# A change to a kernel

A Trainium2 kernel in raw Bass. Each change is traced through the code before it is run; then its result is given, and at the end why.

## The inputs

From the reference program:

~~~python
D_MODEL = 1024
BATCH = 1
SEQ = 256
DEPTH = 2
PLE_DIM = 256
ROPE_THETA = 500000.0
NORM_EPS = 1e-6
Q_BLOCK = 128
DA_HEADS = 4
DA_DQK = 64
DA_DV = 2 * DA_DQK
DA_ROT = DA_DQK // 4
SSD_HEADS = 8
SSD_HEADDIM = 64
SSD_DINNER = SSD_HEADS * SSD_HEADDIM
SSD_GROUPS = 2
SSD_DSTATE = 128
SSD_CONV = 4
SSD_CHUNK = 128
SSD_CONV_DIM = SSD_DINNER + 2 * SSD_GROUPS * SSD_DSTATE
GLA_HEADS = 4
GLA_DK = 64
GLA_DV = 128
GLA_GATE_RANK = 16
GLA_GATE_NORMALIZER = 16.0
GLA_CHUNK = 64
DA_WIDTH = DA_HEADS * DA_DV
GLA_WIDTH = GLA_HEADS * GLA_DV
MIX_WIDTH = DA_WIDTH + SSD_DINNER + GLA_WIDTH
D_FF = -(-8 * D_MODEL // (3 * 256)) * 256
IN_SIZES = (
    DA_HEADS * 2 * DA_DQK,
    DA_HEADS * 2 * DA_DQK,
    DA_WIDTH,
    SSD_DINNER,
    SSD_CONV_DIM,
    SSD_HEADS,
    GLA_HEADS * GLA_DK,
    GLA_HEADS * GLA_DK,
    GLA_WIDTH,
    GLA_WIDTH,
    GLA_GATE_RANK,
)
IN_COLS = sum(IN_SIZES)
IN_SPLITS = tuple(int(v) for v in np.cumsum(IN_SIZES)[:-1])
GRID_W = 64
def setup_inputs(seed=0):
    out = dict(first_inputs(seed))
    for name, value in second_inputs(seed + 1).items():
        if name != "x":
            out[name + "_2"] = value
    return out
def setup_inputs(seed=0):
    import zlib
    import numpy as np
    out = dict(_drawn_inputs(seed))
    spreads = {}
    factors = {'da_q_norm': 5.827,
     'da_k_norm': 5.687,
     'da_lambda_q1': 3.985,
     'da_lambda_k2': 3.571,
     'da_sub_norm': 5.723,
     'ssd_conv_b': 2.929,
     'ssd_norm': 4.286,
     'gla_b_gate': 8.0,
     'gla_norm': 7.376,
     'ffn_norm': 3.332,
     'mla_qa_norm_2': 28.653,
     'ada_b_2': 8.0,
     'norm_pre_2': 3.695,
     'norm_post_2': 7.349,
     'hg_o_norm_2': 8.0,
     'mla_kva_norm_2': 8.0}
    for name, (base, spread) in spreads.items():
        noise = np.random.default_rng([zlib.crc32(name.encode()), seed]).standard_normal(out[name].shape)
        drawn = base * np.exp(spread * noise) if base else spread * noise
        out[name] = __import__('jax').numpy.asarray(drawn.astype(out[name].dtype))
    for name, factor in factors.items():
        out[name] = (out[name] * factor).astype(out[name].dtype)
    return out
~~~

## The kernel

This version passes the check below. Parts that the changes do not touch are left out, as marked.

~~~python
import math
from contextlib import ExitStack
import numpy as np
import concourse.bass as bass
from concourse import mybir
P = 128
D = 1024
S = 256
CTX = 256
DEPTH = 2
EPS = 1e-6
NT = S // P
KC = D // P
PLE = 256
DA_H, DQK, DV = 4, 64, 128
# ... lines 16 to 24 left out
NH = DI // P
PE_D = 64
QR, KVR = D // 4, D // 8
MLA_SCALE = (128 + 64) ** -0.5
# ... lines 29 to 35 stand in the diff
    for name, n in CONST_COLS.items():
        where[name] = (at, at + n)
        at += n
    return where, at
def constants():
    where, width = const_slices()
    c = np.zeros((P, width), np.float32)
    def put(name, value):
        a, b = where[name]
        c[:, a:b] = value
    k, q = np.arange(P)[:, None], np.arange(P)[None, :]
    put("ident", k == q)
    put("upper", k <= q)
# ... lines 49 to 54 stand in the diff
    tok = np.arange(S)
    inv = np.float32(10000.0) ** (-np.arange(0, 32, 2, dtype=np.float32) / np.float32(32))
    ang = np.concatenate([(tok // 64).astype(np.float32)[:, None] * inv,
# ... lines 58 to 62 left out
    for lev in range(NLEV):
# ... lines 64 to 67 left out
class Turns:
# ... lines 69 to 74 left out
    def buf(self, name):
        p = self.at[name] % 2
        return self.area[:, p * 1024:(p + 1) * 1024]
    def wait_free(self, eng, name, i=0):
        k = self.at[name]
        eng.wait_ge(self.free[k % 2], i * (self.n // 2) + k // 2 + 1)
    def wait_filled(self, eng, name, i=0):
        eng.wait_ge(self.filled, i * self.n + (self.start + self.at[name] + 1))
    def wait_filled_before(self, eng, name, i=0):
        eng.wait_ge(self.filled, i * self.n + (self.start - self.n + self.at[name] + 1))
    def done(self, ins):
        ins.then_inc(self.filled, 1)
    def release(self, ins, name):
        ins.then_inc(self.free[self.at[name] % 2], 1)
class Ring:
# ... lines 90 to 97 left out
    def slot(self, name):
        return self.slots[:, self.at[name] % self.r, :]
    def wait_free(self, eng, name, i=0):
        k, f = self.at[name], len(self.free)
        eng.wait_ge(self.free[k % f], i * (self.n // f) + k // f + 1)
    def all_free(self, eng, i=0):
# ... lines 104 to 107 left out
    def wait_ready(self, eng, name, i=0):
# ... lines 109 to 111 left out
    def used(self, ins, name=None):
        ins.then_inc(self.free[self.at[name] % len(self.free) if name else 0], 1)
class Split:
    def __init__(self, high, low, high_ready, low_ready, free, pieces, turns, ends):
        self.high, self.low, self.high_ready, self.low_ready, self.free = high, low, high_ready, low_ready, free
        self.names = [n for n, _ in pieces]
        self.at = {n: k for k, n in enumerate(self.names)}
        self.by = dict(pieces)
        self.n, self.r = len(pieces), high.shape[1]
        assert self.n % self.r == 0
        self.turn = {n: sum(e == self.by[n] for _, e in pieces[:k + 1]) for k, (n, _) in enumerate(pieces)}
        self.per = {e: sum(e == x for _, x in pieces) for e in low_ready}
        self.turns, self.ends = turns, ends
        self.counted = [n for n in self.names if n not in ends]
        assert all(n in ends or n in self.counted[-self.r:] for n in self.names[-self.r:])
    def hi(self, name):
        return self.high[:, self.at[name] % self.r, :]
    def lo(self, name):
        return self.low[:, self.at[name] % self.r, :]
    def wait_free(self, eng, name, i=0):
        k = self.at[name] - self.r
        last = self.names[k]
        if last in self.ends:
            (self.turns.wait_filled if k >= 0 else self.turns.wait_filled_before)(eng, self.ends[last], i)
        else:
            eng.wait_ge(self.free, i * len(self.counted) + (self.counted.index(last) + 1 + (self.r if k >= 0 else self.r - len(self.counted))))
    def high_done(self, ins):
        ins.then_inc(self.high_ready, 1)
    def wait_high(self, eng, name, i=0):
        eng.wait_ge(self.high_ready, i * self.n + self.at[name] + 1)
    def low_done(self, ins, name):
        ins.then_inc(self.low_ready[self.by[name]], 1)
    def wait_low(self, eng, name, i=0):
        eng.wait_ge(self.low_ready[self.by[name]], i * self.per[self.by[name]] + self.turn[name])
    def used(self, ins, name):
        assert name in self.counted
        ins.then_inc(self.free, 1)
def program(nc, d, out):
    f32, f32r, i32 = mybir.dt.float32, mybir.dt.float32r, mybir.dt.int32
    ALU, ACT, AX = mybir.AluOpType, mybir.ActivationFunctionType, mybir.AxisListType
    V, A, T, G = nc.vector, nc.scalar, nc.tensor, nc.gpsimd
    ctx = ExitStack()
    with ctx:
        def sb(name, cols, dt=f32):
            return ctx.enter_context(nc.sbuf_tensor(name, [P, cols], dt))
        sems = {}
        def sem(name):
            if name not in sems:
                sems[name] = ctx.enter_context(nc.semaphore(name))
            return sems[name]
        where, n_const = const_slices()
        cst = sb("cst", n_const)
        C = {n: cst[:, a:b] for n, (a, b) in where.items()}
        ident, upper, ones = C["ident"], C["upper"], C["ones"]
# ... lines 166 to 177 stand in the diff
        def float32r_views(parts):
            cuts = {0, work.shape[1]}
# ... lines 180 to 191 left out
        pm = ctx.enter_context(nc.psum_tensor("pm", [P, 2048], f32))
# ... lines 193 to 195 left out
            def take(self, n):
                self.at += n
                assert self.at <= self.tile.shape[1], self.at
                return self.tile[:, self.at - n:self.at]
        bp = Bump(prm)
        p_qkg, p_lam, p_sub = bp.take(2 * DQK), bp.take(4 * DQK), bp.take(DV)
        p_ssdn, p_glan = bp.take(512), bp.take(GLA_V)
        p_dtb, p_alog, p_dskip = bp.take(8), bp.take(8), bp.take(8)
        p_attn, p_ffn = bp.take(KC), bp.take(KC)
        p_convw, p_convb, p_bgate = bp.take(32), bp.take(8), bp.take(2)
# ... lines 206 to 216 stand in the diff
        xn, aT = w.take(2048), w.take(2048)
        gu = w.take(FC * S)
# ... lines 219 to 221 left out
        dav = w.take(1024)
        sz_at = w.at
# ... lines 224 to 230 stand in the diff
        pT = w.take(NT * PLE)
# ... lines 232 to 237 stand in the diff
        qk_jt = qk.rearrange("p (t j n) -> p t j n", t=NT, j=2)
        pp, psig = mix[:, 0:2048], mix[:, 2048:3072]
# ... lines 240 to 264 left out
        class Event:
            def __init__(self, name, n=1, start=0):
                self.sem, self.n, self.start = sem(name), n, start
            def wait(self, eng, i, k=None):
                eng.wait_ge(self.sem, i * self.n + ((self.n if k is None else k) + self.start))
            def set(self, ins):
                ins.then_inc(self.sem, 1)
# ... lines 272 to 304 left out
        M = Turns(pm, sem("mixer_psum_filled"), [sem("mixer_psum_free0"), sem("mixer_psum_free1")],
                  ["norm0a", "norm0b", "small", "qT", "kT", "gate", "xsT", "score0", "bcum", "score1", "cumb0", "cumb1", "cb", "score2",
                   "state", "kendT", "mod0", "gla_att", "attT0", "modT0", "gla_st0", "gla_st1", "attT1", "pv", "mod1", "ydiag", "yoff", "modT1",
                   "mod2", "gla_out", "mix0", "modT2", "mod3", "mix1", "modT3", "mix2", "norm1a", "norm1b", "hT_a", "hT_b"])
# ... lines 309 to 336 left out
        cols = lambda name, i: d[name][i].rearrange("(c p) -> p c", p=P)
        def rows(name, i):
            return d[name][i].rearrange("(o n) -> o n", o=1).to_broadcast([P, d[name].shape[1]])
        TOK = CTX + S
        TT = TOK // P
        GH = 2
        NG = NH // GH
        J = GH * TT
# ... lines 345 to 347 left out
        oT = w2.take(NH * TOK)
# ... lines 349 to 352 left out
        running = (set0[:, 0:4096], ring[:, 3 * 4096:])
        decays = (set0[:, 4096:], raw[:, 8 * 1024:])
        QB, KF, KB, QF = range(4)
        DB, DF = range(2)
        array = lambda ap, k: ap[:, k * 1024:(k + 1) * 1024]
        k_both, z_in = raw3[:, 4, :], raw3[:, 5, :]
# ... lines 359 to 366 left out
        def halves_of(b, first, second, lev, at=0, width=1024):
            pair = running[b]
            h, base = 1 << lev, pair.offset + first * 1024 + at
            return bass.AP(pair.tensor, base, [list(pair.ap[0]), [2 * h, width // (2 * h)], [(second - first) * 1024 + h, 2], [1, h]])
        k_level = prm[:, 512:1536]
# ... lines 372 to 378 left out
        thousands = lambda ap: ap.rearrange("p (s n) -> p s n", n=1024)
        w3 = Bump(work)
# ... lines 381 to 386 left out
        vv = w3.take(TT * DI)
        vv3 = q3(vv, TT)
        qpe = w3.take(NT * NH * PE_D)
# ... lines 390 to 396 stand in the diff
        rt = vv[:, 6144:8192]
# ... lines 398 to 403 stand in the diff
        HG_ORDER = ("gf", "gb", "q", "v", "z")
        HG_PIECES = ("gf0", "gf1", "gb0", "gb1", "q0", "q1", "v0", "v1", "z0", "z1")
        pair_pieces = [f"{n}_{b}" for b in range(2) for n in HG_PIECES]
        HW = Ring(thousands(oT[:, 6 * 1024:]), [sem(f"hg_weights_ready{k}") for k in range(2)], [sem("hg_slot_free")], [(n, 1) for n in pair_pieces])
# ... lines 408 to 417 stand in the diff
        MGEMM = Turns(pg, sem("mla_gemm_filled"), [sem("mla_gemm_free0"), sem("mla_gemm_free1")],
                      ["y0a", "y0b", "y1a", "y1b", "qkv_c", "qkv_l"] + [f"z{k}" for k in range(4)]
                      + ["qn0", "qn1", "qp0", "qn2", "qn3", "qp1"] + [f"kn{k}" for k in range(8)] + [f"v{k}" for k in range(8)]
# ... lines 421 to 427 stand in the diff
        h_q, h_g, h_v, h_z = Event("hg_q_in"), Event("hg_gates_in", 2), Event("hg_v_in"), Event("hg_z_in")
        h_den, h_f, h_ks = Event("hg_denominators", 2), Event("hg_forget_gates"), Event("hg_k_summed")
# ... lines 430 to 435 stand in the diff
        m_qkv, m_qn, m_z = sem("qkv_in"), sem("latents_normed"), sem("mla_z_in")
        m_aT, m_kT = sem("qaT_in"), sem("kva_kpe_in")
        m_qp, m_qpr, m_qpT, m_kn, m_vv = sem("qpe_in"), sem("qpe_roped"), sem("qpeT_in"), sem("heads_in"), sem("mla_v_in")
        m_mx, m_p, m_pn, m_pT, m_o = sem("score_max"), sem("score_exp"), sem("probs_ready"), sem("probsT_in"), sem("mla_out")
        m_yfs, m_fin = sem("y_final_squares"), sem("out_ready")
# ... lines 441 to 450 stand in the diff
            sp.sem_inc(HS.free, HS.r)
            sp.sem_inc(HGEMM.filled, HGEMM.start)
# ... lines 453 to 456 left out
            GEMM.wait_filled(sp, "pleg1", DEPTH - 1)
            with sp.Fori(0, NG // 2) as n:
                for b in range(2):
                    for name in HG_PIECES:
                        which, half = hg_order[name[:-1]], int(name[-1])
                        HW.wait_free(sp, f"{name}_{b}", n)
                        sp.sem_inc(steps_apart, 1)
                        rows, cols_ = (slice(4 * half, 4 * half + 4), slice(0, 256)) if name[0] in "vz" else (slice(0, KC), slice(P * half, P * half + P))
                        dst = HW.slot(f"{name}_{b}").rearrange("p (c n) -> p c n", n=256 if name[0] in "vz" else P)
                        HW.loaded(sp.dma_start(dst, hg_w[which, n * 2 + b, :, rows, cols_]), f"{name}_{b}")
            HW.all_free(sp, NG // 2)
            HGEMM.wait_filled(sp, "z1", NG // 2 - 1)
            def piece(name, dst, src):
# ... lines 470 to 472 left out
            for n in range(2):
                if n == 1:
                    h_oT.wait(sp, NG - 1)
# ... lines 476 to 491 left out
            sp.dma_start(tok(out[0]), h3).then_inc(out_done, 16)
            sp.wait_ge(out_done, 16)
        def second_pool_early(pool):
            for i in range(DEPTH):
                pool.dma_start(p_pre[:, i * KC:(i + 1) * KC], cols("norm_pre_2", i)).then_inc(loaded_s2, 16)
                pool.dma_start(p_post[:, i * KC:(i + 1) * KC], cols("norm_post_2", i)).then_inc(loaded_s2, 16)
            pool.dma_start(p_qan, cols("mla_qa_norm_2", 0)).then_inc(loaded_s2, 16)
            pool.dma_start(p_kvan, cols("mla_kva_norm_2", 0)).then_inc(loaded_s2, 16)
        def second_pool(pool):
# ... lines 501 to 515 stand in the diff
            act.wait_ge(loaded_ctx, 16)
            for t in range(TT):
                src = xctx3[:, t, :] if t < NT else h3[:, t - NT, :]
# ... lines 519 to 521 left out
                if t == NT - 1:
                    act.wait_ge(e_h.sem, 3 * DEPTH + 1)
            def evac(n, b, name):
                dst, func, scale, event = dict(
                    q=(q_in(b), ACT.Silu, 1.0, h_q), v=(v_in(b), ACT.Copy, 1.0, h_v), z=(z_in, ACT.Silu, 1.0, h_z),
                    gf=(array(running[b], KF), ACT.Exp, -1.0, h_g), gb=(array(running[b], KB), ACT.Exp, -1.0, h_g))[name]
                HGEMM.wait_filled(act, f"{name}{b}", n)
                HGEMM.release(A.activation(dst, HGEMM.buf(f"{name}{b}"), func, scale=scale), f"{name}{b}")
                event.set(act.drain())
            def high(n, b, *names):
                for piece in names:
                    name = f"{piece}_{b}"
                    HW.wait_ready(act, name, n)
# ... lines 535 to 572 stand in the diff
                    HM.wait_filled(act, name, g)
                    HM.release(A.copy(hkendT[:, k * 768:(k + 1) * 768], HM.buf(name)[:, 0:768]), name)
                    h_keT.set(act.drain())
                if nxt:
# ... lines 577 to 587 stand in the diff
            evac(0, 0, "gf")
# ... lines 589 to 604 stand in the diff
                MM.release(A.copy(gtb[:, s * D:(s + 1) * D], MM.buf(f"gt{s}")), f"gt{s}")
                act.drain().then_inc(m_gtb, 1)
# ... lines 607 to 628 left out
            MM.wait_filled(act, "gt2")
# ... lines 630 to 634 left out
            MM.wait_filled(act, "kvpe")
# ... lines 636 to 681 left out
        def second_pe(pe):
            def mm(out_, lhsT, rhs, first=True, last=True):
                return T.matmul(out_, lhsT, rhs, start=first, stop=last)
            def tr(out_, in_):
                return T.transpose(out_, in_, ident)
# ... lines 687 to 702 left out
            def project(n, b, unit):
                name, half = HG_ORDER[unit // 2], unit % 2
                pieces = [f"{name}{k}_{b}" for k in range(2)]
                if half == 0:
                    HGEMM.wait_free(pe, f"{name}{b}", n)
                o_ = HGEMM.buf(f"{name}{b}")
                if name in ("v", "z"):
                    if half == 0:
                        for p_ in pieces:
                            HS.wait_low(pe, p_, n)
                    wt = [tuple(x.rearrange("p (c n) -> p c n", n=256) for x in (HS.hi(p_), HS.lo(p_))) for p_ in pieces]
# ... lines 714 to 717 left out
                else:
                    HS.wait_low(pe, pieces[half], n)
                    wt = [x.rearrange("p (c n) -> p c n", n=P) for x in (HS.hi(pieces[half]), HS.lo(pieces[half]))]
                    for c in range(KC):
                        last = triple(o_[:, half * 512:(half + 1) * 512], [x[:, c, :] for x in wt], hT_split[c], c == 0, c == KC - 1)
                if half:
# ... lines 724 to 737 stand in the diff
                h_q.wait(pe, n * 2 + b)
                turns.wait_free(pe, "diag", turn)
                for j in range(J):
                    cs = slice(j * P, (j + 1) * P)
                    last = mm(turns.buf("diag")[:, cs], k_both[:, cs], q_in(b)[:, cs])
                turns.done(last)
            def out_head(n, hd, tiles=range(TT)):
# ... lines 745 to 751 left out
                wt = MW.slot(name).rearrange("p (c n) -> p c n", c=KC)
                for t in tiles:
                    y_ = f"y{n}{'ab'[t // 2]}"
                    last = mm(MGEMM.buf(y_)[:, (t % 2) * 512:(t % 2 + 1) * 512], oT3[:, hd, t * P:(t + 1) * P], wt[:, c, :], hd == 0, hd == NH - 1)
                    if hd == NH - 1 and t % 2:
                        MGEMM.done(last)
# ... lines 758 to 764 stand in the diff
                    if nxt:
                        for unit in units:
                            project(*nxt, unit)
                    else:
                        for _ in range(heads):
# ... lines 770 to 779 stand in the diff
                    HM.wait_free(pe, name, g)
                    for c, t in enumerate(tiles):
                        for a in range(GH):
# ... lines 783 to 789 stand in the diff
                    HM.wait_free(pe, name, g)
                    for c, t in enumerate(tiles):
                        for a in range(GH):
# ... lines 793 to 797 left out
                else:
                    HM.wait_free(pe, "diag", g)
# ... lines 800 to 803 left out
                HM.wait_free(pe, "o", g)
                for t in range(TT):
                    for a in range(GH):
                        o_ = HM.buf("o")[:, (t * GH + a) * P:(t * GH + a + 1) * P]
                        cs = slice((a * TT + t) * P, (a * TT + t + 1) * P)
                        parts = [(maps[:, cs], v4[:, t, a, :])]
                        if t > 0:
                            parts.append((array(running[b], QF)[:, cs], states5[:, t - 1, 0, a, :]))
                        if t != 1:
                            parts.append((array(running[b], QB)[:, cs], states5[:, {0: 0, 3: 1, 2: 2}[t], 1, a, :]))
# ... lines 814 to 835 stand in the diff
                MM.wait_free(pe, name)
                for c in range(2):
                    last = mm(MM.buf(name)[:, c * 512:(c + 1) * 512], ones, dg[:, c * 512:(c + 1) * 512])
                MM.done(last)
            h_oT.wait(pe, NG - 1)
# ... lines 841 to 849 left out
            wt = MW.slot("qkv")[:, 0:KC * 448].rearrange("p (c n) -> p c n", c=KC)
# ... lines 851 to 859 left out
            MW.used(pe.drain())
            pe.wait_ge(m_gt, 3)
            spread("gt2")
            for k in range(4):
# ... lines 864 to 866 left out
                wt = MW.slot(name).rearrange("p (c n) -> p c n", c=KC)
# ... lines 868 to 871 left out
                MW.used(pe.drain())
            pe.wait_ge(m_qn, 1)
            MM.wait_free(pe, "qaT")
# ... lines 875 to 878 left out
            MM.wait_free(pe, "kvpe")
# ... lines 880 to 957 left out
            for k in range(4):
# ... lines 959 to 968 left out
                MW.used(pe.drain())
        def second_dve(dve):
            dve.wait_ge(loaded_s2, 16 * (2 * DEPTH + 2))
# ... lines 972 to 981 left out
            def stream_norm(xc_, dst, sq, sig, streams=range(2)):
                for s in streams:
                    dve.wait_ge(sq, s + 1)
# ... lines 985 to 992 left out
            def stream_in(names, i, sig, split=False, streams=range(2)):
                for a in (2 * s_ + f_ for s_ in streams for f_ in range(2)):
# ... lines 995 to 997 left out
                    for c in range(4):
                        k, cs = 4 * f + c, slice(s * S, (s + 1) * S)
                        dst = hT_split[k][0][:, cs] if split else hT3[:, k, cs]
                        last = V.tensor_scalar(dst, MM.buf(name)[:, c * S:(c + 1) * S], g1[:, 2 * k + m_:2 * k + m_ + 1],
                                               mods4[:, i, k, m_:m_ + 1], ALU.mult, ALU.add)
                    if split:
# ... lines 1004 to 1009 left out
                        for c in range(4):
                            hi, lo = (x[:, s * S:(s + 1) * S] for x in hT_split[4 * f + c])
                            last = V.tensor_tensor(lo, y_[:, c * S:(c + 1) * S], hi.bitcast(f32), ALU.subtract)
                        dve.drain()
# ... lines 1014 to 1023 stand in the diff
            maps3 = q3(maps, J)
            j3 = lambda ap: q3(ap, J)
# ... lines 1026 to 1037 left out
            def queries_in(n, b):
# ... lines 1039 to 1041 left out
                h_ops.set(dve.drain())
# ... lines 1043 to 1051 left out
                V.tensor_tensor(dec[:, :, :, 0, 0], dec[:, :, :, 0, 0], dec[:, :, :, 1, 0], ALU.mult)
                dve.drain()
            def keep(lev, turns, name, turn):
# ... lines 1055 to 1076 stand in the diff
                    V.tensor_copy(states5[:, 0, k, :, :], src[:, 0])
                    dve.drain()
# ... lines 1079 to 1085 left out
                    HM.release(last, name)
                h_S.set(dve.drain())
# ... lines 1088 to 1124 stand in the diff
                dve.drain().then_inc(m_gt, 1)
            diag(ctx_lat[0], 1)
# ... lines 1127 to 1179 left out
                last = V.tensor_scalar(qaT[:, c * S:(c + 1) * S], MM.buf("qaT")[:, c * S:(c + 1) * S], p_qan[:, c:c + 1], None, ALU.mult)
# ... lines 1181 to 1235 left out
        def _(sp):
# ... lines 1237 to 1250 left out
            def layer_parameters(i):
# ... lines 1252 to 1265 left out
                for dst, src in small_loads:
                    sp.dma_start(dst, src).then_inc(loaded_prm, 16)
# ... lines 1268 to 1271 left out
            with sp.Fori(0, DEPTH) as i:
# ... lines 1273 to 1304 left out
                for k, name in enumerate(ple_pieces):
                    if k < 4:
                        piece(name, i, (lambda s: whole2(s[:, 0:512]), wp[:, :, 256 * k:256 * k + 256]))
                    else:
                        piece(name, i, (whole8, wpg[:, :, 256 * (k - 4):256 * (k - 4) + 256]))
            second_sp(sp)
# ... lines 1311 to 1316 stand in the diff
            with pool.Fori(0, DEPTH) as i:
                pool.dma_start(p_attn, cols("attn_norm", i)).then_inc(loaded_attn, 16)
# ... lines 1319 to 1338 left out
        def _(act):
# ... lines 1340 to 1343 left out
            A.activation(scc, scc, ACT.Silu).then_inc(silu_c, 1)
            act.wait_ge(loaded_h, 16)
            with act.Fori(0, DEPTH) as i:
                def squares(k, turn):
                    e_h.wait(act, i, turn)
# ... lines 1349 to 1358 left out
                def q_and_k():
# ... lines 1360 to 1365 left out
                    A.copy(kTz4[0:64, :, 0, :], kTb[0:64])
                    M.release(A.copy(kTz4[64:128, :, 1, :], kTb[64:128]), "kT")
# ... lines 1368 to 1374 stand in the diff
                    e_xs.set(A.activation(xc, xc, ACT.Silu))
                def gate_logs():
                    e_abs.wait(act, i)
                    A.activation(gax, gax, ACT.Exp, scale=-1.0)
                    A.activation(dtl, dtl, ACT.Exp, scale=-1.0)
                    A.activation(aneg, p_alog, ACT.Exp)
                    A.activation(lam[:, 2:4], lam[:, 0:2], ACT.Exp)
                    act.drain()
                    A.activation(gax, gax, ACT.Ln, bias=1.0)
                    A.activation(dtl, dtl, ACT.Ln, bias=1.0)
                    e_ln.set(act.drain())
# ... lines 1386 to 1478 left out
        def _(pe):
# ... lines 1480 to 1482 left out
            with pe.Fori(0, DEPTH) as i:
                def mm(out_, lhsT, rhs, first=True, last=True):
                    return T.matmul(out_, lhsT, rhs, start=first, stop=last)
                def tr(out_, in_):
                    return T.transpose(out_, in_, ident)
# ... lines 1488 to 1525 left out
                def columns_by_tokens(name, a_T, places, turn=None):
                    for hf in range(2):
                        wt = weights(f"{name}_{hf}", KC, 256)
# ... lines 1529 to 1540 left out
                def rows_to_width(turns, pieces, lhs):
# ... lines 1542 to 1544 left out
                    for name in pieces:
                        wt = weights(name, 2, D)
# ... lines 1547 to 1564 left out
                wt = weights("small", KC, 24)
# ... lines 1566 to 1576 left out
                def modulation(k):
                    M.wait_free(pe, f"mod{k}", i)
                    for a in range(3 * k, 3 * k + 3):
# ... lines 1580 to 1586 stand in the diff
                        W.used(last, f"ada{a}")
                def modulation_columns(k):
# ... lines 1589 to 1595 stand in the diff
                    keys = (t + 1) * P
                    for k, m_ in enumerate(maps):
# ... lines 1598 to 1767 left out
        def bc(ap, shape, *axes):
            for a in axes:
                ap = ap.unsqueeze(a)
            return ap.to_broadcast([P, *shape])
# ... lines 1772 to 1783 left out
        def group_rstd(dve, y, sq, groups, width, x=None):
# ... lines 1785 to 1797 left out
                V.tensor_scalar(ang[:, t * 8:t * 8 + 8], C["inv_freq"], posf[:, t:t + 1], None, ALU.mult)
# ... lines 1799 to 1822 left out
                def release(ins, name):
                    M.release(ins, name)
# ... lines 1825 to 2142 left out
~~~

## The check

Each version is built for the chip and then run in the instruction-level simulator with its race detector on. The run must end, and the outputs must be finite and agree with the reference within bounds. A version can fail by a data race, a semaphore race, a deadlock, NaN or inf, wrong values, a read of memory that it has not written, or a refusal by the build. The simulator fills memory that was never written with NaN and refuses most reads of bytes that still belong to an earlier tile.

## Change 1, to the kernel above

~~~diff
--- before.py
+++ after.py
@@ -29,7 +29,7 @@
 C_DAQ, C_DAK, C_DAV, C_Z, C_XBC, C_DT = 0, 512, 1024, 1536, 2048, 3072
 C_GQ, C_GV, C_GG, C_LR = 3080, 3592, 4104, 4616
 NLEV = 7
-CONST_COLS = dict(ident=128, upper=128, chunk_upper=128, causal=256, ones=128, inv_freq=8,
+CONST_COLS = dict(ident=128, upper=128, chunk_upper=128, causal=256, ones=128, inv_freq=8, streams=2,
                   ax_cos=NT * 32, ax_sin=NT * 32)
 def const_slices():
     at, where = 0, {}
@@ -49,6 +49,7 @@
     put("chunk_upper", (k <= q) & (k // 64 == q // 64))
     put("causal", np.concatenate([np.zeros((P, P)), np.where(q <= k, 0.0, -1e30)], axis=1))
     put("ones", 1.0)
+    put("streams", k % 32 == np.arange(2)[None, :])
     put("inv_freq", np.float32(500000.0) ** (-np.arange(0, ROT, 2, dtype=np.float32) / np.float32(ROT)))
     init = [0.8 - 0.6 * math.exp(-0.3 * i) for i in range(DEPTH)]
     lam = np.array([[[v, 1.0 - v]] * P for v in init], np.float32)
@@ -166,12 +167,12 @@
         h = sb("h", NT * D)
         h3 = h[:].rearrange("p (t n) -> p t n", t=NT)
         prm = sb("prm", 1712)
-        prm2 = sb("prm2", 340)
+        prm2 = sb("prm2", 340 + 30 * KC)
         posi = sb("posi", NT, i32)
         with nc.sbuf_tensor("ring", [P, 4 * 4096], f32) as ring:
             pass
         ring_r = sb("ring_r", 4 * 4096, f32r)
-        with nc.sbuf_tensor("work", [P, 31800], f32) as work:
+        with nc.sbuf_tensor("work", [P, 31536], f32) as work:
             pass
         start = lambda ap: ap.offset % work.shape[1]
         views = []
@@ -206,11 +207,11 @@
         p_wg2, p_li = bp.take(256), bp.take(2)
         convw3 = p_convw.rearrange("p (j c) -> p j c", j=4)
         b2 = Bump(prm2)
-        scc, p_adab, mods = b2.take(2 * KC), b2.take(24), b2.take(DEPTH * 48)
+        scc, p_adab, mods = b2.take(32 * KC), b2.take(24), b2.take(DEPTH * 48)
         p_pre, p_post, p_qan, p_kvan = b2.take(DEPTH * KC), b2.take(DEPTH * KC), b2.take(QR // P), b2.take(1)
         g1, gtp = b2.take(2 * KC), b2.take(2 * KC)
         st_a, st_b, st_c, st_m = b2.take(8), b2.take(8), b2.take(8), b2.take(8)
-        scc3 = scc.rearrange("p (c s) -> p c s", s=2)
+        scc3 = scc.rearrange("p (c s) -> p c s", s=32)
         mods4 = mods.rearrange("p (i c s) -> p i c s", i=DEPTH, s=2)
         q3 = lambda ap, a: ap.rearrange("p (a b) -> p a b", a=a)
         w = Bump(work)
@@ -224,7 +225,7 @@
         sz, sg, gqk, gv = (w.take(1024) for _ in range(4))
         xbc = w.take(8 * 259)
         xc, mix = w.take(2048), w.take(NT * MIX)
-        xde, st, bmT = w.take(512), w.take(512), w.take(256)
+        xde, st = w.take(512), w.take(512)
         gxa = w.take(1024)
         gx, gax, kendT = gxa[:, 0:512], gxa[:, 512:1024], gxa[:, 0:768]
         geb, gei, gqd, gqA, gqB, gkA, gkB = (w.take(512) for _ in range(7))
@@ -232,6 +233,7 @@
         kinvz, gatT, cbm, Sz = xn[:, 0:1024], xn[:, 1024:2048], aT[:, 0:512], aT[:, 512:2048]
         attn = qk[:, 0:1536]
         xh, xdt = xbc[:, 0:1024], xbc[:, 1024:2048]
+        bmT = gatT[:, 0:256]
         at1T, mod_rows = gqk, gqk[:, 0:768]
         ptok, junk = mix[:, 0:512], big
         gqA_to_gkB = work[:, w.at - 2560:w.at - 512]
@@ -390,7 +392,7 @@
         qpeT = w3.take(NH // 2 * S)
         kpeT2 = w3.take(2 * TOK)
         kvaT, qaT = w3.take(TOK), w3.take(2 * S)
-        gtb2 = w3.take(D)
+        gtb2 = prm[:, 512:512 + D]
         qkv = vv[:, 2048:2048 + 2 * 448]
         kvc = vv[:, 4096:4096 + 2 * 192]
         kpe = vv[:, 5120:5120 + TT * P]
@@ -398,6 +400,7 @@
         x3n, xctx_m = set0[:, 0:4096], vv[:, 0:2048]
         hq_tmp = qpeT
         n_a2, n_b2, n_c2 = p_lam[:, 0:8], p_lam[:, 8:16], p_lam[:, 16:24]
+        p_ogain = p_lam[:, 24:25]
         pr_ = qpe
         prT = work[:, 29696:29696 + 1024]
         y3 = knT[:, 0:2048]
@@ -408,10 +411,10 @@
         PAIR = [f"{n}{b}" for b in range(2) for n in HG_ORDER]
         HGEMM = Turns(pg, sem("hg_gemm_filled"), [sem("hg_gemm_free0"), sem("hg_gemm_free1")], PAIR, ahead=True)
         hg_last_of = {n: n[:-3] + n[-1] for n in pair_pieces if n[0] in "vz" or n[-3] == "1"}
-        HS = Split(thousands(ring_r[:, 0:4096]), thousands(ring_r[:, 4096:8192]), sem("hg_high_ready"), dict(pool=sem("hg_low_ready")),
-                   sem("hg_split_free"), [(n, "pool") for n in pair_pieces], HGEMM, hg_last_of)
+        HS = Split(thousands(ring_r[:, 0:4096]), thousands(ring_r[:, 4096:8192]), sem("hg_high_ready"), dict(dve=sem("hg_low_ready")),
+                   sem("hg_split_free"), [(n, "dve") for n in pair_pieces], HGEMM, hg_last_of)
         HM = Turns(pm, sem("hg_psum_filled"), [sem("hg_psum_free0"), sem("hg_psum_free1")],
-                   [f"lev{v}" for v in range(NLEV)] + ["keF", "keB", "stF", "stB", "diag", "o", "oT"])
+                   [f"lev{v}" for v in range(1, NLEV)] + ["keF", "keB", "stF", "stB", "diag", "o", "lev0", "oT"])
         m_pieces = ([(f"hgo{k}", 1) for k in range(4)] + [("qkv", 1)] + [(f"z{k}", 1) for k in range(4)]
                     + [("qb0", 1), ("qb1", 1), ("kvb", 1)] + [(f"mo{k}", 1) for k in range(4)])
         MW = Ring(ring3, [sem(f"mla_weights_ready{s}") for s in range(4)], [sem("mla_slot_free")], m_pieces)
@@ -421,7 +424,7 @@
                       + [f"s{k}" for k in range(NH)] + ["out_t0", "out_t1"])
         heads_order = [f"{n}{k}" for k in range(NH) for n in ("pT", "o")]
         MM = Turns(pm, sem("mla_psum_filled"), [sem("mla_psum_free0"), sem("mla_psum_free1")],
-                   ["h0", "h1", "h2", "h3", "diag", "gt0", "gt1", "n0", "n1", "n2", "n3", "gt2", "qaT", "kvpe", "qpeT0", "qpeT1"] + heads_order)
+                   ["h0", "h1", "h2", "h3", "diag", "lev0", "gt0", "gt1", "n0", "n1", "n2", "n3", "gt2", "qaT", "kvpe", "qpeT0", "qpeT1"] + heads_order + ["none"])
         all_turns = [HGEMM, HM, MGEMM, MM]
         loaded_s2, loaded_ctx, loaded_on, loaded_mask = sem("second_params_loaded"), sem("ctx_loaded"), sem("second_gains_loaded"), sem("masks_loaded")
         s2_sq, s2_xn, s2_hT, s2_g = sem("hg_squares"), sem("hg_rows_normed"), sem("hg_input_ready"), sem("hg_done")
@@ -430,6 +433,7 @@
         h_ops, h_klev = Event("hg_operands", NLEV), Event("hg_level_keys", NLEV)
         h_iops, h_keT = Event("hg_state_operands"), Event("hg_kendT_in", 2)
         h_S, h_map, h_og, h_oT = Event("hg_states"), Event("hg_maps"), Event("hg_out_normed"), Event("hg_oT_in")
+        h_oz, h_sq = Event("hg_out_gated", 2), Event("hg_out_squares")
         h_free = Event("hg_raw_used")
         m_gt, m_gtb, m_y, m_ysq = sem("post_gains"), sem("post_gains_in"), sem("y_in"), sem("y_squares")
         m_x, m_xn, m_hT, m_sq = sem("ctx_updated"), sem("mla_rows_normed"), sem("mla_input_ready"), sem("mla_squares")
@@ -441,10 +445,15 @@
         hg_w = d["hg_w_in_2"][0].rearrange("(c p) (k g n) -> k g p c n", p=P, k=5, g=NG)
         hg_order = {"q": 0, "v": 1, "gf": 2, "gb": 3, "z": 4}
         tok = lambda ap: ap.rearrange("(t p) n -> p t n", p=P)
-        def pairs_loop(eng, body):
-            with eng.Fori(0, NG // 2 - 1) as n:
-                body(n, True)
-            body(NG // 2 - 1, False)
+        def all_groups(eng, group):
+            group(0, 0, (0, 1), (1, 0), None)
+            with eng.Fori(0, NG // 2 - 2) as n:
+                group(n, 1, (n + 1, 0), (n + 1, 1), n * 2)
+                group(n + 1, 0, (n + 1, 1), (n + 2, 0), n * 2 + 1)
+            n = NG // 2 - 2
+            group(n, 1, (n + 1, 0), (n + 1, 1), n * 2)
+            group(n + 1, 0, (n + 1, 1), None, n * 2 + 1)
+            group(n + 1, 1, None, None, n * 2 + 2)
         def second_sp(sp):
             for r in (HW, MW):
                 sp.sem_inc(r.free[0], r.r)
@@ -501,15 +510,8 @@
             pool.wait_ge(e_h.sem, 3 * DEPTH)
             pool.dma_start(xctx3, tok(d["ctx_2"][0])).then_inc(loaded_ctx, 16)
             pool.wait_ge(e_h.sem, 3 * DEPTH + 1)
-            pool.dma_start(p_sub, rows("hg_o_norm_2", 0)).then_inc(loaded_on, 16)
+            pool.dma_start(p_ogain, cols("hg_o_norm_2", 0)).then_inc(loaded_on, 16)
             pool.dma_start(oT[:, 2048:2048 + (NLEV + 1) * P], d["hmask"]).then_inc(loaded_mask, 16)
-            with pool.Fori(0, NG // 2) as n:
-                for b in range(2):
-                    for piece in HG_PIECES:
-                        name = f"{piece}_{b}"
-                        HS.wait_high(pool, name, n)
-                        HW.used(G.tensor_tensor(HS.lo(name), HW.slot(name), HS.hi(name).bitcast(f32), ALU.subtract), name)
-                        HS.low_done(pool.drain(), name)
             h_free.wait(pool, NG - 1)
             pool.dma_start(q3(xctx_m, NT), tok(d["ctx_2"][0])).then_inc(loaded_ctx, 16)
         def second_act(act):
@@ -535,38 +537,50 @@
                     HS.wait_free(act, name, n)
                     A.activation(HS.hi(name), HW.slot(name), ACT.Copy)
                     HS.high_done(act.drain())
-            def forget_gates(n, b):
+            def gate_logs(n, b):
                 h_den.wait(act, n * 2 + b)
                 A.activation(decays[b], decays[b], ACT.Ln)
                 act.drain()
+            def forget_gates(n, b):
                 A.activation(decays[b], decays[b], ACT.Exp, scale=-1.0)
                 h_f.set(act.drain())
-            def group(n, b, nxt, after):
+            def keys_of_level(n, b, lev):
                 g = n * 2 + b
-                def keys_of_level(lev):
-                    h_ops.wait(act, g, lev + 1)
-                    A.copy(k_level.rearrange("p (n r m) -> p n r m", r=2, m=1 << lev), halves_of(b, KF, KB, lev))
-                    h_klev.set(act.drain())
-                keys_of_level(0)
+                h_ops.wait(act, g, lev + 1)
+                A.copy(k_level.rearrange("p (n r m) -> p n r m", r=2, m=1 << lev), halves_of(b, KF, KB, lev))
+                h_klev.set(act.drain())
+            def out_transposed(g):
+                HM.wait_filled(act, "oT", g)
+                dst = oT.rearrange("p (g n) -> p g n", g=NG)
+                dst = dst[:, g, :] if isinstance(g, int) else dst[:, bass.ds(g, 1), :].rearrange("p a n -> p (a n)")
+                HM.release(A.activation(dst, HM.buf("oT"), ACT.Copy, scale=p_ogain), "oT")
+                h_oT.set(act.drain())
+            def group(n, b, nxt, after, prev):
+                g = n * 2 + b
                 if nxt:
-                    high(*nxt, "gb0", "gb1")
-                keys_of_level(1)
-                keys_of_level(2)
+                    high(*nxt, "gb0")
+                keys_of_level(n, b, 1)
+                if nxt:
+                    high(*nxt, "gb1")
+                if prev is not None:
+                    out_transposed(prev)
+                keys_of_level(n, b, 2)
                 if nxt:
                     high(*nxt, "q0")
                     evac(*nxt, "gf")
-                keys_of_level(3)
-                if nxt:
                     high(*nxt, "q1")
-                keys_of_level(4)
+                keys_of_level(n, b, 3)
+                keys_of_level(n, b, 4)
                 if nxt:
                     evac(*nxt, "gb")
-                    high(*nxt, "v0", "v1")
-                keys_of_level(5)
+                    high(*nxt, "v0")
+                keys_of_level(n, b, 5)
+                if nxt:
+                    high(*nxt, "v1")
+                    gate_logs(*nxt)
+                keys_of_level(n, b, 6)
                 if nxt:
                     forget_gates(*nxt)
-                keys_of_level(6)
-                if nxt:
                     evac(*nxt, "q")
                     high(*nxt, "z0", "z1")
                 for k, name in enumerate(("keF", "keB")):
@@ -577,11 +591,13 @@
                     evac(*nxt, "v")
                 if after:
                     high(*after, "gf0", "gf1")
-                HM.wait_filled(act, "oT", g)
-                dst = oT.rearrange("p (g n) -> p g n", g=NG)
-                dst = dst[:, g, :] if isinstance(n, int) else dst[:, bass.ds(g, 1), :].rearrange("p a n -> p (a n)")
-                HM.release(A.copy(dst, HM.buf("oT")), "oT")
-                h_oT.set(act.drain())
+                if nxt:
+                    keys_of_level(*nxt, 0)
+                for j in range(J):
+                    if j % 4 == 0:
+                        h_oz.wait(act, g, j // 4 + 1)
+                    A.activation(array(running[b], QB)[:, j * P:(j + 1) * P], HM.buf("o")[:, j * P:(j + 1) * P], ACT.Square, accum_out=st_a[:, j:j + 1])
+                h_sq.set(act.drain())
                 if nxt:
                     evac(*nxt, "z")
             high(0, 0, *HG_PIECES[:4])
@@ -589,16 +605,17 @@
             high(0, 0, "q0", "q1")
             evac(0, 0, "gb")
             high(0, 0, "v0", "v1")
+            gate_logs(0, 0)
             forget_gates(0, 0)
             evac(0, 0, "q")
             high(0, 0, "z0", "z1")
             evac(0, 0, "v")
             high(0, 1, "gf0", "gf1")
             evac(0, 0, "z")
-            def body(n, more):
-                group(n, 0, (n, 1), (n + 1, 0) if more else None)
-                group(n, 1, (n + 1, 0) if more else None, (n + 1, 1) if more else None)
-            pairs_loop(act, body)
+            keys_of_level(0, 0, 0)
+            act.wait_ge(loaded_on, 16)
+            all_groups(act, group)
+            out_transposed(NG - 1)
             act.wait_ge(m_gt, 1)
             for s in range(2):
                 MM.wait_filled(act, f"gt{s}")
@@ -724,14 +741,20 @@
                     HGEMM.done(last)
                 elif name not in ("v", "z"):
                     HS.used(last, pieces[half])
-            def level(n, b, lev):
-                g = n * 2 + b
+            def level(n, b, lev, turns, turn):
                 name = f"lev{lev}"
-                h_klev.wait(pe, g, lev + 1)
-                HM.wait_free(pe, name, g)
+                h_klev.wait(pe, n * 2 + b, lev + 1)
+                turns.wait_free(pe, name, turn)
                 for j in range(J):
                     cs = slice(j * P, (j + 1) * P)
-                    last = mm(HM.buf(name)[:, cs], k_level[:, cs], halves_of(b, QB, QF, lev, j * P, P))
+                    last = mm(turns.buf(name)[:, cs], k_level[:, cs], halves_of(b, QB, QF, lev, j * P, P))
+                turns.done(last)
+            def out_transposes(g, b):
+                h_og.wait(pe, g)
+                HM.wait_free(pe, "oT", g)
+                for a in range(GH):
+                    for t in range(TT):
+                        last = tr(HM.buf("oT")[:, (a * TT + t) * P:(a * TT + t + 1) * P], array(running[b], QF)[:, (t * GH + a) * P:(t * GH + a + 1) * P])
                 HM.done(last)
             def diagonal(n, b, turns, turn):
                 h_ks.wait(pe, n * 2 + b)
@@ -758,7 +781,7 @@
                 if c == KC - 1 and TT - 1 in tiles:
                     MW.used(pe.drain())
             FWD, BWD = (0, 1, 2), (1, 0, 3)
-            def group(n, b, nxt):
+            def group(n, b, nxt, after, prev):
                 g = n * 2 + b
                 heads_out = iter(range(NH - GH))
                 def between(units, heads):
@@ -770,10 +793,13 @@
                             out_head(0, next(heads_out))
                 if not nxt:
                     h_z.wait(pe, NG - 1)
-                    h_oT.wait(pe, NG - 2)
-                for lev in range(NLEV):
-                    level(n, b, lev)
-                    between([lev], 1)
+                    h_oT.wait(pe, NG - 3)
+                between([0], 0)
+                if prev is not None:
+                    out_transposes(prev, 1 - b)
+                for lev in range(1, NLEV):
+                    level(n, b, lev, HM, g)
+                    between([lev], 2 - lev % 2)
                 v4 = v_in(b).rearrange("p (t a v) -> p t a v", t=TT, a=GH)
                 h_iops.wait(pe, g)
                 for name, src, tiles in (("keF", KF, FWD), ("keB", KB, BWD)):
@@ -783,7 +809,7 @@
                             last = tr(HM.buf(name)[:, (c * GH + a) * P:(c * GH + a + 1) * P],
                                       array(running[b], src)[:, (a * TT + t) * P:(a * TT + t + 1) * P])
                     HM.done(last)
-                between([7], 4)
+                between([7], 1)
                 h_v.wait(pe, g)
                 for k, (name, tiles) in enumerate((("stF", FWD), ("stB", BWD))):
                     h_keT.wait(pe, g, k + 1)
@@ -814,22 +840,22 @@
                         for k, (l_, r_) in enumerate(parts):
                             last = mm(o_, l_, r_, k == 0, k == len(parts) - 1)
                 HM.done(last)
-                between([9], 2)
-                h_og.wait(pe, g)
-                HM.wait_free(pe, "oT", g)
-                for a in range(GH):
-                    for t in range(TT):
-                        last = tr(HM.buf("oT")[:, (a * TT + t) * P:(a * TT + t + 1) * P], array(running[b], QF)[:, (t * GH + a) * P:(t * GH + a + 1) * P])
-                HM.done(last)
+                if not nxt:
+                    h_oT.wait(pe, NG - 2)
+                between([9], 3)
+                if nxt:
+                    level(*nxt, 0, HM, g)
+                else:
+                    HM.wait_free(pe, "lev0", g)
+                    HM.done(tr(HM.buf("lev0")[:, 0:P], ident))
             for unit in range(8):
                 project(0, 0, unit)
             diagonal(0, 0, MM, 0)
             for unit in range(8, 10):
                 project(0, 0, unit)
-            def body(n, more):
-                group(n, 0, (n, 1))
-                group(n, 1, (n + 1, 0) if more else None)
-            pairs_loop(pe, body)
+            level(0, 0, 0, MM, 0)
+            all_groups(pe, group)
+            out_transposes(NG - 1, 1)
             pe.wait_ge(m_gt, 1)
             dg = maps
             def spread(name):
@@ -1014,10 +1040,17 @@
                     MM.release(last, name)
                 dve.drain().then_inc(sig, 1)
             mod_gains(0)
+            def low(n, b, *names):
+                for piece in names:
+                    name = f"{piece}_{b}"
+                    HS.wait_high(dve, name, n)
+                    HW.used(V.tensor_tensor(HS.lo(name), HW.slot(name), HS.hi(name).bitcast(f32), ALU.subtract), name)
+                    HS.low_done(dve.drain(), name)
             stream_norm(xctx3, x2n3, s2_sq, s2_xn)
+            low(0, 0, "gf0")
             stream_in("h", 0, s2_hT, True)
+            low(0, 0, "gf1", "gb0", "gb1")
             dve.wait_ge(loaded_mask, 16)
-            dve.wait_ge(loaded_on, 16)
             V.tensor_copy(hmask, oT[:, 2048:2048 + (NLEV + 1) * P])
             dve.drain()
             mask3 = hmask.rearrange("p (l n) -> p l n", l=NLEV + 1)
@@ -1055,22 +1088,28 @@
                 turns.wait_filled(dve, name, turn)
                 dve.sem_inc(steps_apart, 1)
                 turns.release(V.copy_predicated(maps3, bc(mask3[:, lev, :], [J, P], 1), j3(turns.buf(name))), name)
-            def group(n, b, nxt):
+            def group(n, b, nxt, after, prev):
                 g = n * 2 + b
-                o_, sq = array(running[b], QF), array(running[b], QB)
+                o_ = array(running[b], QF)
                 tF, tB = array(decays[b], DF), array(decays[b], DB)
+                lows = (("gf1",), ("gb0",), ("gb1",), ("q0", "q1"), ("v0",), ("v1",), ())
                 for lev in range(NLEV):
-                    HM.wait_filled(dve, f"lev{lev}", g)
+                    turns, turn = (HM, g) if lev else (MM, 0) if prev is None else (HM, prev)
+                    turns.wait_filled(dve, f"lev{lev}", turn)
                     dve.sem_inc(steps_apart, 1)
                     grow(b, lev, h_ops if lev < NLEV - 1 else h_iops)
-                    keep(lev, HM, f"lev{lev}", g)
+                    keep(lev, turns, f"lev{lev}", turn)
                     if nxt and lev == 2:
                         denominators(*nxt, 0)
                     if nxt and lev == 4:
                         denominators(*nxt, 1)
+                    if nxt:
+                        low(*nxt, *lows[lev])
                     if nxt and lev == 6:
                         keys(*nxt)
                 h_map.set(dve.drain())
+                if nxt:
+                    low(*nxt, "z0", "z1")
                 for k, (name, tiles, tot) in enumerate((("stF", (0, 1, 2), tF), ("stB", (1, 0, 3), tB))):
                     HM.wait_filled(dve, name, g)
                     src = HM.buf(name)[:, 0:768].rearrange("p (c a v) -> p c a v", c=3, a=GH)
@@ -1088,37 +1127,36 @@
                 if nxt:
                     queries_in(*nxt)
                 HM.wait_filled(dve, "o", g)
-                HM.release(V.tensor_copy(o_, HM.buf("o")), "o")
+                h_z.wait(dve, g)
+                for k in range(2):
+                    cs = slice(k * 512, (k + 1) * 512)
+                    h_oz.set(V.tensor_tensor(o_[:, cs], HM.buf("o")[:, cs], z_in[:, cs], ALU.mult))
                 if nxt:
                     keep(NLEV, HM, "diag", g)
                 else:
                     HM.wait_filled(dve, "diag", g)
                     HM.release(dve.drain(), "diag")
-                dve.drain()
-                V.tensor_tensor(sq, o_, o_, ALU.mult)
-                dve.drain()
-                V.tensor_reduce(st_a[:, 0:J], j3(sq), AX.X, ALU.add)
-                dve.drain()
-                V.tensor_scalar(st_b[:, 0:J], st_a[:, 0:J], 1.0 / P, EPS, ALU.mult, ALU.add)
+                    HM.wait_filled(dve, "lev0", g)
+                    HM.release(dve.drain(), "lev0")
+                if after:
+                    low(*after, "gf0")
+                h_sq.wait(dve, g)
+                HM.release(V.tensor_scalar(st_b[:, 0:J], st_a[:, 0:J], 1.0 / P, EPS, ALU.mult, ALU.add), "o")
                 dve.drain()
                 rsqrt(dve, st_c[:, 0:J], st_b[:, 0:J], st_m[:, 0:J])
                 V.tensor_tensor(j3(o_), j3(o_), bc(st_c, [J, P], 2), ALU.mult)
-                dve.drain()
-                V.tensor_tensor(j3(o_), j3(o_), bc(p_sub, [J, P], 1), ALU.mult)
-                dve.drain()
-                h_z.wait(dve, g)
-                V.tensor_tensor(o_, o_, z_in, ALU.mult)
                 h_og.set(dve.drain())
                 h_free.set(dve.drain())
             denominators(0, 0, 0)
+            low(0, 0, "q0", "q1")
             denominators(0, 0, 1)
+            low(0, 0, "v0", "v1")
             keys(0, 0)
+            low(0, 0, "z0", "z1")
             keep(NLEV, MM, "diag", 0)
             queries_in(0, 0)
-            def body(n, more):
-                group(n, 0, (n, 1))
-                group(n, 1, (n + 1, 0) if more else None)
-            pairs_loop(dve, body)
+            low(0, 1, "gf0")
+            all_groups(dve, group)
             mod_gains_post = gtp.rearrange("p (c s) -> p c s", s=2)
             def diag(s, count):
                 V.tensor_tensor(q3(maps, KC), bc(ident, [KC, P], 1), bc(mod_gains_post[:, :, s], [KC, P], 2), ALU.mult)
@@ -1311,6 +1349,8 @@
         @block.gpsimd
         def _(pool):
             pool.dma_start(posi[:], d["positions"][0].rearrange("(t p) -> p t", p=P)).then_inc(loaded_pos, 16)
+            G.memset(scc, 0.0)
+            pool.drain()
             pool.dma_start(scc3[:, :, 0], d["c_2"][0].rearrange("(c p) -> p c", p=P)).then_inc(loaded_c, 16)
             pool.dma_start(scc3[:, :, 1], d["c_ctx_2"].rearrange("(c p) -> p c", p=P)).then_inc(loaded_c, 16)
             second_pool_early(pool)
@@ -1368,7 +1408,7 @@
                     e_kT.set(act.drain())
                 def modulation_rows(k):
                     M.wait_filled(act, f"mod{k}", i)
-                    M.release(A.copy(mod_rows[0:2, :], M.buf(f"mod{k}")[0:2, 0:768]), f"mod{k}")
+                    M.release(A.copy(mod_rows, M.buf(f"mod{k}")[:, 0:768]), f"mod{k}")
                     e_mrow.set(act.drain())
                 def silu_conv():
                     e_conv.wait(act, i)
@@ -1580,7 +1620,8 @@
                         W.wait_ready(pe, f"ada{a}", i)
                         wt = W.slot(f"ada{a}").rearrange("p (c n) -> p c n", c=KC)
                         for c in range(KC):
-                            last = mm(M.buf(f"mod{k}")[0:2, (a % 3) * 256:(a % 3 + 1) * 256], scc3[:, c, :], wt[:, c, :], c == 0, c == KC - 1)
+                            rows_ = slice(c % 4 * 32, c % 4 * 32 + 32)
+                            last = mm(M.buf(f"mod{k}")[rows_, (a % 3) * 256:(a % 3 + 1) * 256], scc3[:, c, :], wt[:, c, :], c < 4, c >= 4)
                         if a % 3 == 2:
                             M.done(last)
                             last = pe.drain()
@@ -1589,7 +1630,7 @@
                     e_mrow.wait(pe, i, k + 1)
                     M.wait_free(pe, f"modT{k}", i)
                     for c in range(6):
-                        last = mm(M.buf(f"modT{k}")[:, 2 * c:2 * c + 2], mod_rows[0:2, c * P:(c + 1) * P], ident[0:2, 0:2])
+                        last = mm(M.buf(f"modT{k}")[:, 2 * c:2 * c + 2], mod_rows[:, c * P:(c + 1) * P], C["streams"])
                     M.done(last)
                 def scores(name, maps, t):
                     M.wait_free(pe, name, i)
~~~

### Trace

1. Inventory, in diff order.
 - Constants: `streams` (2 columns).
 - Space: `prm2` grows by 240 columns; `work` shrinks by 264.
 - Layout: `scc` gets stride 32. `bmT` moves into `gatT`, `gtb2` into `prm[:, 512:1536]`, and the output gain into `p_lam[:, 24:25]`.
 - Splitting: the low halves move from GpSimd to VectorE.
 - PSUM turns: HM becomes lev1..lev6, keF, keB, stF, stB, diag, o, lev0, oT. MM gains `lev0` and `none`.
 - Loop: `all_groups` replaces `pairs_loop`. Level 0 runs one group ahead; the output transpose runs one group late.
 - Output norm: squares move to ScalarE, with new events `h_oz` (2 per group) and `h_sq`.
 - Modulation: four column tiles, then a sum through `streams`.

2. Space. The printed `b2` takes are 256+24+96+16+16+2+1+16+16+32 = 475, within 580. Net SBUF change is +240+2-264 = -22 columns. `gtb2` was w3's last printed take before the views, and `k_level` occupies the same prm columns. Can `gt2` overwrite live keys? `gt2` is evacuated after all groups, when level 6 of the last group is consumed. That closes.

3. Modulation. `scc` is zeroed and `pool.drain()` precedes the two DMAs, so columns 2..31 are zero and Silu(0)=0. For c=0..3 the outputs are partitions 0, 32, 64, 96 with start true; c=4..7 accumulate in the same quadrants. Does one start clear another open sum? The Trainium skill's PSUM page says a clear covers the bank times the written quadrants, so the four sums are separate. a%3=0 and 1 share bank 0, but a=0 is complete before a=1 starts; its data stays. All 128 rows by 768 columns are written before `A.copy(mod_rows, ...)`. `streams` is 1 at rows k%32==s, so the matmul adds the four partials. `mod_rows` uses the same columns of `gqk` as before, where rows 0 and 1 were already overwritten.

4. `bmT` in `gatT`. The M order places `state` before `gla_att`, which fits a B operand that is dead before `gatT` is written. The lines that write and read both are left out, so no failure can be shown.

5. Turn counts. HM has 14 names, 7 per buffer; MM has 50. HM parity: lev1 0, lev2 1, diag 0, o 1, lev0 0, oT 1. PE fills oT(prev) first, then lev1..lev6, ..., o, lev0 of the next group: exactly the listed order. `gt0` (index 6) needs free[0] at 4: initial 1 (lines left out) plus h0, h2, diag. `gt1` needs 4: 1 plus h1, h3, lev0. Counts agree.

6. Handover MM to HM. May HM lev1 write buffer 0 while MM diag is read? lev1 needs `h_klev` 2, which needs `h_ops` 2 from group 0's `grow`, after `keep(NLEV, MM, "diag", 0)` and `queries_in`. HM lev2 needs `h_ops` 3, set after `keep(0, MM, ...)`. Both are drained in between.

7. `k_level` is one buffer. `keys_of_level(*nxt, 0)` waits on `queries_in(nxt)`, which VectorE runs after lev6 and stB are filled. Level 1 keys wait until VectorE has seen lev0 filled. `h_klev` and `h_ops` still make 7 per group.

8. Prologue of the split ring: HW has two slots and HS four. High q0 needs low gb0, issued before `denominators(0,0,0)`. High v0 needs low q0, issued after denominators 0, which needs evac gf, earlier on ScalarE. `gate_logs` follows high v1, whose HW slot needs low q1, issued before denominators 1. High z0 and z1 need low v0 and v1, issued before `keys`. High (0,1) gf0 and gf1 need low z0 and z1, issued after `keys`, and `forget_gates` is already past. No cycle.

9. Middle group. gb0 high: low gf0 came at the end of the previous group. gb1 high: low gf1 after lev0. q0: low gb0 after lev1. evac gf then permits denominators 0, low gb1, and high q1. Lows q0 and q1 follow lev3; evac gb and high v0 come before denominators 1 ends and low v0. high v1 and `gate_logs` precede keys 6, needing only lev4's denominators. `forget_gates` frees `keys`; high z0 and z1 need lows v0 and v1, already given at lev4 and lev5. The next gf0 and gf1 need lows z0 and z1, placed before the states. HS reuse of q1, v1 and z1 rests on filled GEMM turns already projected. No cycle.

10. Delayed transpose. PE waits `h_og(prev)`, and buffer 1 needs `o` released; that release is on the `tensor_scalar` after `h_sq.wait`. `running[1-b]` QF is next written by `queries_in(nxt)` after stB is filled, behind the transposes in PE's order. ScalarE's `out_transposed(prev)` precedes keys 2, so lev2 gets buffer 1.

11. Output norm. VectorE reads bank 0 of `o`, sets `h_oz` 1, then reads bank 1. ScalarE squares j=0..3 (bank 0) after 1 and j=4..7 (bank 1) after 2. Could they collide? Each ScalarE bank waits for the VectorE instruction on that bank to complete; meanwhile `keep` reads buffer 0. The QB junk write follows the `o` matmuls through `h_oz`. `z_in` is overwritten only after both `h_oz` waits. The squares use o without z, then rstd multiplies o*z, and the gain per v is applied after the transpose as a per-partition scale: the same value. `o_` is reread after drains.

12. Last group. Heads issued before the later `h_oT.wait(pe, NG - 2)`: 9 in levels, 1 at [7], and the [8] count (not printed) must be 1 from the old total 7+4+1+2=14. That makes 11, heads 0..10; `NG - 3` covers 0..11. Then three more reach 14. The dummy lev0 is filled and released. oT(6) overwrites HW slot 0 after z1 of group 7 was split. `h_oT.wait(pe, NG - 1)` stands directly after `spread`'s definition, before its calls.

13. Operands. `o*z` has one PSUM input. `scale=p_ogain` is a [P,1] pointer, and `act.wait_ge(loaded_on, 16)` precedes its first use. GpSimd's memset is in SBUF.

14. Weighing: no printed line gives a fault. The riskiest new access is the ScalarE square of `o` beside VectorE, closed by `h_oz.wait(act, g, j // 4 + 1)`. The remaining doubt is `bmT` inside `gatT`, whose lines are left out. The forecast is a pass.

Verdict before the run: it passes the check (chance of passing: 80 in 100).

### Result

The version passed the check. It also gave the right result on a Trainium2 chip.

## Why change 1 passed

A near version failed with a data race:

~~~text
PsumBankConflict: PSUM bank conflict (core 0): DVE READ(pm) and the earlier Activation READ(pm) both use PSUM bank 6, partitions 0-31, and nothing orders them: the earlier instruction is Activation instruction #312 and engine DVE is only synchronized with Activation instructions through #304.
Prior Instruction I-2105 : ACT Activation out=[dt.float32@work_set+22912:[[31536, 128], [1, 128]], dt.float32@prm2_set+446:[[580, 128], [1, 1]]] in=[dt.float32@pm_set+1408:[[2048, 128], [1, 128]], 0, 1, 0] func=ActivationFunctionType.Square 
[cut]
~~~

From that version to this one:

~~~diff
--- before.py
+++ after.py
@@ -434,5 +434,5 @@
         h_iops, h_keT = Event("hg_state_operands"), Event("hg_kendT_in", 2)
         h_S, h_map, h_og, h_oT = Event("hg_states"), Event("hg_maps"), Event("hg_out_normed"), Event("hg_oT_in")
-        h_oz, h_sq = Event("hg_out_gated"), Event("hg_out_squares")
+        h_oz, h_sq = Event("hg_out_gated", 2), Event("hg_out_squares")
         h_free = Event("hg_raw_used")
         m_gt, m_gtb, m_y, m_ysq = sem("post_gains"), sem("post_gains_in"), sem("y_in"), sem("y_squares")
@@ -594,10 +594,10 @@
                 if nxt:
                     keys_of_level(*nxt, 0)
-                HM.wait_filled(act, "o", g)
                 for j in range(J):
+                    if j % 4 == 0:
+                        h_oz.wait(act, g, j // 4 + 1)
                     A.activation(array(running[b], QB)[:, j * P:(j + 1) * P], HM.buf("o")[:, j * P:(j + 1) * P], ACT.Square, accum_out=st_a[:, j:j + 1])
                 h_sq.set(act.drain())
                 if nxt:
-                    h_oz.wait(act, g)
                     evac(*nxt, "z")
             high(0, 0, *HG_PIECES[:4])
@@ -1129,6 +1129,7 @@
                 HM.wait_filled(dve, "o", g)
                 h_z.wait(dve, g)
-                V.tensor_tensor(o_, HM.buf("o"), z_in, ALU.mult)
-                h_oz.set(dve.drain())
+                for k in range(2):
+                    cs = slice(k * 512, (k + 1) * 512)
+                    h_oz.set(V.tensor_tensor(o_[:, cs], HM.buf("o")[:, cs], z_in[:, cs], ALU.mult))
                 if nxt:
                     keep(NLEV, HM, "diag", g)
~~~

The weakest place is PSUM turn `o`, which VectorE multiplies by `z_in` while ScalarE squares the same values. Each `V.tensor_tensor` reads 512 fp32 columns, one bank, and carries its own `h_oz.set`. ScalarE waits with `h_oz.wait(act, g, j // 4 + 1)` at j=0 and j=4, so it enters a bank only after VectorE's read of that bank has completed. `HM.release(V.tensor_scalar(...), "o")` comes after `h_sq.wait(dve, g)`, which covers both readers before the buffer is refilled. Meanwhile `keep` reads `diag`, in buffer 0.

The near version let both engines start after `HM.wait_filled(..., "o", g)`; VectorE's further wait, `h_z.wait(dve, g)`, is for the evacuation of `z_in` and does not order it against the squares. Its single `h_oz` protected only the later overwrite of `z_in`. The message shows a Square at pm column 1408 = 1024 + 3*128, with its sum at prm2 column 446 = 443 + 3. That is j=3, in the first bank of `o`. The DVE read is not named; it is likely `V.tensor_tensor(o_, HM.buf("o"), z_in, ALU.mult)`.

The deciding rule is in the message and on the Trainium skill's PSUM page: two engines may not use one bank and quadrant at once, even when both only read. The page reports error 1004 and wrong read data for this on trn2. The near version on a chip: not run.

The trace in hindsight. Step 11 decided it: it asked whether the two readers of `o` could collide and closed the question bank by bank with the two `h_oz` waits, which are the lines the near version lacked. The recount gives 475 columns, 14 HM names, 50 MM names, nine heads in the levels and eleven before the last wait.

Step 4 (`bmT` inside `gatT`), the initial count in step 5 and the [8] head count in step 12 rested on left-out lines. For the `bmT` overlap, the simulator run showed no fault and the chip gave the right result.

To carry over. When a second engine starts reading a PSUM tile that another engine also reads, check for a completion wait between the two reads in each bank and quadrant; a shared wait on the fill does not order them.
